# A change to a kernel

A Trainium2 kernel in Tile. Each change is traced through the code before it is run; then its result is given, and at the end why.

## The inputs

From the reference program:

~~~python
D_MODEL = 1024
BATCH = 1
SEQ = 512
DEPTH = 2
N_META = 16
CHUNK = 64
SUB = 16
RET_HEADS = 4
RET_DK = 128
RET_DV = 128
GLA_HEADS = 4
GLA_DK = 64
GLA_DV = 128
GLA_GATE_RANK = 16
GLA_TAU = 16.0
D_FF = 2816
CONV_W = 3
ROPE_BASE = 10000.0
EPS = 1e-6
RET_QK = RET_HEADS * RET_DK
RET_V = RET_HEADS * RET_DV
GLA_QK = GLA_HEADS * GLA_DK
GLA_V = GLA_HEADS * GLA_DV
D_MIX = RET_V + GLA_V
IN_SPLITS = (RET_QK, RET_QK, RET_V, RET_V, GLA_QK, GLA_QK, GLA_V, GLA_V, GLA_GATE_RANK)
IN_WIDTH = 2 * RET_QK + 2 * RET_V + 2 * GLA_QK + 2 * GLA_V + GLA_GATE_RANK
kernel_name = "hybrid_retention_gla_convffn"
_drawn_inputs = setup_inputs
def setup_inputs(seed: int = 0) -> dict:
    key = jax.random.key(seed)
    ks = jax.random.split(key, 18)
    nrm = lambda k, shape, s: jax.random.normal(k, shape, jnp.float32) * s
    gain = lambda k, shape: 1.0 + 0.02 * jax.random.normal(k, shape, jnp.float32)
    return {
        "x": nrm(ks[0], (BATCH, SEQ, D_MODEL), 1.0),
        "meta_tokens": nrm(ks[1], (N_META, D_MODEL), 1.0),
        "pre_mix_norm": gain(ks[2], (DEPTH, D_MODEL)),
        "w_in": nrm(ks[3], (DEPTH, D_MODEL, IN_WIDTH), D_MODEL ** -0.5),
        "gla_gate_w2": nrm(ks[4], (DEPTH, GLA_GATE_RANK, GLA_QK), GLA_GATE_RANK ** -0.5),
        "gla_gate_b": nrm(ks[5], (DEPTH, GLA_QK), 0.1),
        "ret_norm_w": gain(ks[6], (DEPTH, RET_V)),
        "gla_norm_w": gain(ks[7], (DEPTH, GLA_V)),
        "w_out": nrm(ks[8], (DEPTH, D_MIX, D_MODEL), D_MIX ** -0.5),
        "post_mix_norm": gain(ks[9], (DEPTH, D_MODEL)),
        "pre_ffn_norm": gain(ks[10], (DEPTH, D_MODEL)),
        "ffn_up": nrm(ks[11], (DEPTH, D_MODEL, 2 * D_FF), D_MODEL ** -0.5),
        "ffn_conv_w": nrm(ks[12], (DEPTH, CONV_W, 2 * D_FF), CONV_W ** -0.5),
        "ffn_conv_b": nrm(ks[13], (DEPTH, 2 * D_FF), 0.02),
        "ffn_down": nrm(ks[14], (DEPTH, D_FF, D_MODEL), D_FF ** -0.5),
        "post_ffn_norm": gain(ks[15], (DEPTH, D_MODEL)),
    }
def setup_inputs(seed=0):
    import zlib
    import numpy as np
    out = dict(_drawn_inputs(seed))
    spreads = {}
    factors = {'ret_norm_w': 2.885, 'gla_norm_w': 3.08, 'post_ffn_norm': 2.822}
    for name, (base, spread) in spreads.items():
        noise = np.random.default_rng([zlib.crc32(name.encode()), seed]).standard_normal(out[name].shape)
        drawn = base * np.exp(spread * noise) if base else spread * noise
        out[name] = __import__('jax').numpy.asarray(drawn.astype(out[name].dtype))
    for name, factor in factors.items():
        out[name] = (out[name] * factor).astype(out[name].dtype)
    return out
~~~

## The kernel

This version passes the check below. Parts that the changes do not touch are left out, as marked.

~~~python
import math
from contextlib import ExitStack
import concourse.bass as bass
import concourse.tile as tile
from concourse import mybir
from concourse._compat import with_exitstack
F16 = mybir.dt.float16
F32 = mybir.dt.float32
U8 = mybir.dt.uint8
AF = mybir.ActivationFunctionType
ALU = mybir.AluOpType
P = 128
NMETA = 16
SEQ = 512
L = NMETA + SEQ
D = 1024
KD = D // P
DEPTH = 2
INW = 3600
DFF = 2816
KF = DFF // P
NH = 4
EPS = 1e-6
TAU = 16.0
ROPE_BASE = 10000.0
CHUNKS = [(0, 128), (128, 128), (256, 128), (384, 128), (512, 16)]
HALF = 256
SPLIT = 232
WN = max(272, L - SPLIT)
LEVELS = [1, 2, 4, 8, 16, 32, 64]
SX = 8.0
SW = 128.0
SA = 8.0
IXW = 1.0 / (SX * SW)
IW = 1.0 / SW
TICK = 2
STAGES = 4
UNITS = 10
SLOTS = 41
AHEAD = 10
LEAD = 7
ULEAD = 5
MIX = (3, 7)
WARM = 20
IAW = 1.0 / (SA * SW)
C_RQ, C_RK, C_RV, C_RG, C_GQ, C_GK, C_GV, C_GR, C_GA = 0, 512, 1024, 1536, 2048, 2304, 2560, 3072, 3584
R_PRE, R_POST, R_PREF, R_POSTF, R_RET, R_GLA, R_GB = 0, 16, 32, 48, 64, 72, 80
NROW = 84
TILES = [("ga", 0)] + [(nm, h) for nm, n in (("gk", 2), ("gq", 2), ("gv", 4)) for h in range(n)]
TILES += [(nm, 2 * i + j) for i in range(2) for nm in ("rk", "rq", "rv") for j in range(2)]
TILES += [(nm, h) for nm in ("gr", "rg") for h in range(4)]
KPARTS = ((0, 8), (8, 8), (16, 6))
class Block:
    def __init__(self, kern, src, nk, c0, w):
        self.kern, self.src, self.nk, self.c0, self.w = kern, src, nk, c0, w
        self.unit = self.st = None
    def load(self):
        st = self.st = self.kern.stage.tile([P, self.nk, self.w], F32, tag="stage", name="st")
        self.kern.nc.sync.dma_start(st, self.src[:, self.c0 : self.c0 + self.w].rearrange("(k p) c -> p k c", p=P))
    def fetch(self):
        if self.unit is not None:
            return
        nc = self.kern.nc
        if self.st is None:
            self.load()
        st = self.st
        if self.w < 64:
            self.unit = self.kern.wpool.tile([P, self.nk, 2, self.w], F16, tag="unit", name="unit")
            u = self.unit.rearrange("p k i c -> p i k c")
        else:
            u = self.unit = self.kern.wpool.tile([P, 2, self.nk, self.w], F16, tag="unit", name="unit")
        nc.scalar.activation(u[:, 0], st, AF.Copy, scale=SW)
        nc.vector.scalar_tensor_tensor(out=u[:, 1], in0=st, scalar=SW, in1=u[:, 0], op0=ALU.mult, op1=ALU.subtract)
class Kern:
    def __init__(self, ctx, tc, a):
        self.tc, self.nc, self.a = tc, tc.nc, a
        nc = self.nc
        pool = lambda name, bufs, **kw: ctx.enter_context(tc.tile_pool(name=name, bufs=bufs, **kw))
        self.const = pool("const", 1)
        self.stage = pool("stage", STAGES)
        self.wpool = pool("wpool", UNITS)
        self.gen = pool("gen", SLOTS)
        self.small = pool("small", 4)
        self.pmm = pool("pmm", 3, space=bass.MemoryType.PSUM)
        self.pmx = pool("pmx", 5, space=bass.MemoryType.PSUM)
        self.bg = []
        self.rate = 1
    def spawn(self, gen):
        self.bg.append(gen)
    def tick(self, n=1):
        for _ in range(n):
            i = 0
            while i < len(self.bg):
                try:
                    if next(self.bg[i]) is None:
                        break
                    i += 1
                except StopIteration:
                    self.bg.pop(i)
    def finish(self, gen):
        if gen in self.bg:
            self.bg.remove(gen)
        for _ in gen:
            pass
    def drain(self):
        while self.bg:
            self.tick(TICK)
    def g(self, shape, dt=F32, name="g"):
        return self.gen.tile(shape, dt, tag="g", name=name)
    def sm(self, shape, name, dt=F32, bufs=None):
        return self.small.tile(shape, dt, tag=name, name=name, **({"bufs": bufs} if bufs else {}))
    def mm(self, shape, name="mm"):
        return self.pmm.tile(shape, F32, tag="mm", name=name)
    def mx(self, shape, name="mx"):
        return self.pmx.tile(shape, F32, tag="mx", name=name)
    def constants(self):
        nc, a, c = self.nc, self.a, self.const
        self.ident = c.tile([P, P], F32, name="ident")
        self.ones = c.tile([P, P], F32, name="ones")
        self.mhalf = c.tile([P, 8], F32, name="mhalf")
        self.par = c.tile([P, NROW], F32, name="par")
        self.pars = c.tile([P, 48], F32, name="pars")
        self.cvec = c.tile([P, 4 * 88], F32, name="cvec")
        nc.gpsimd.memset(self.ones, 1.0)
        nc.gpsimd.memset(self.mhalf, -0.5)
        nc.sync.dma_start(self.ident, a["c_ident"])
    def first_gains(self, r0):
        nc = self.nc
        pt = self.mx([P, 16], "ptc")
        nc.tensor.transpose(pt, r0[:16, :], self.ident[:16, :16])
        nc.vector.tensor_copy(self.par[:, 0:16], pt)
        nc.vector.tensor_scalar(out=self.pars[:, 0:16], in0=pt, scalar1=SX, scalar2=None, op0=ALU.mult)
    def gains(self):
        nc, a = self.nc, self.a
        rows = [self.g([P, P], F32, "rows") for i in range(5)]
        for nm, off in (("post_mix_norm", R_POST), ("pre_ffn_norm", R_PREF), ("post_ffn_norm", R_POSTF),
                        ("ret_norm_w", R_RET), ("gla_norm_w", R_GLA), ("gla_gate_b", R_GB)):
            n = 2 * a[nm].shape[1] // P
# ... lines 139 to 144 left out
        pt = self.mx([P, 512], "ptc")
# ... lines 146 to 153 left out
    def mixer_constants(self):
        nc, a, c = self.nc, self.a, self.const
        self.mask = c.tile([P, len(LEVELS), 64], U8, name="mask")
        mf = self.g([P, len(LEVELS), 64], F32, "maskf")
        nc.sync.dma_start(mf, a["c_mask"].rearrange("p (l c) -> p l c", l=len(LEVELS)))
        nc.gpsimd.tensor_copy(out=self.mask, in_=mf)
        self.decay = c.tile([P, 2, NH, 5], F32, name="decay")
        nc.sync.dma_start(self.decay, a["c_decay"])
        yield
    def tables(self):
        nc, a = self.nc, self.a
        self.cosT = self.g([P, L], F32, "cosT")
        self.sinT = self.g([P, L], F32, "sinT")
        self.tri = self.g([P, P], F32, "tri")
        nc.sync.dma_start(self.cosT, a["c_cos"])
        nc.sync.dma_start(self.sinT, a["c_sin"])
        nc.sync.dma_start(self.tri, a["c_tri"])
        yield
    def rstd(self, ss, n, scale, eps, w=P):
        nc = self.nc
        t = self.sm([P, 8], "rs_t")
        r = self.sm([P, 8], "rs_r")
        if not isinstance(eps, float):
            nc.vector.tensor_tensor(out=t[:w, :n], in0=ss, in1=eps, op=ALU.add)
        else:
            nc.vector.tensor_scalar(out=t[:w, :n], in0=ss, scalar1=scale, scalar2=eps, op0=ALU.mult, op1=ALU.add)
        nc.gpsimd.tensor_tensor(out=r[:w, :n], in0=t[:w, :n], in1=self.mhalf[:w, :n], op=ALU.pow)
        return r
    def split(self, dst, src, n0, n1):
        self.nc.scalar.activation(dst[:, 0, n0:n1], src, AF.Copy)
        self.nc.vector.tensor_tensor(out=dst[:, 1, n0:n1], in0=src, in1=dst[:, 0, n0:n1], op=ALU.subtract)
    def token_rstd(self, acc, n0, n1, out):
        nc = self.nc
        n = n1 - n0
        nk = next(i for i in range(1, 9) if n % i == 0 and n // i <= P)
        w = n // nk
        st = self.mx([P, 8], "nst")
        for i in range(nk):
            nc.tensor.matmul(st[:w, i : i + 1], acc[:, i * w : (i + 1) * w], self.ones[:, :1], start=True, stop=True)
        r = self.rstd(st[:w, :nk], nk, 1.0 / D, EPS, w)
# ... lines 194 to 199 left out
        out.append(bc)
    def sumsq(self, acc, k, src, n, last):
        nc = self.nc
        if k == 0:
            nc.scalar.activation(acc[:, :n], src, AF.Square)
        else:
            sq = self.sm([P, WN], "sq", bufs=3)
            nc.scalar.activation(sq[:, :n], src, AF.Square)
            eng = nc.vector if last else nc.gpsimd
            eng.tensor_tensor(out=acc[:, :n], in0=acc[:, :n], in1=sq[:, :n], op=ALU.add)
    def norms(self, m, acc, xh, n0, n1, rpost, rpre):
        nc = self.nc
        n = n1 - n0
# ... lines 213 to 233 left out
    def product(self, ps, units, rhs, n0, n1):
        nc = self.nc
        n = n1 - n0
        tot = len(units)
        for i, ((w, kk), x) in enumerate(zip(units, rhs)):
            nc.tensor.matmul(ps[:, :n], w[:, 0, kk, :], x[:, 0, n0:n1], start=i == 0, stop=False)
            nc.tensor.matmul(ps[:, :n], w[:, 0, kk, :], x[:, 1, n0:n1], start=False, stop=False)
            nc.tensor.matmul(ps[:, :n], w[:, 1, kk, :], x[:, 0, n0:n1], start=False, stop=i == tot - 1)
            if i % 8 == 7 and i + 1 < tot:
                self.tick(self.rate)
    def load_x(self):
        nc, a = self.nc, self.a
        self.xh = [self.g([P, 2, L], F16, "xh") for _ in range(KD)]
        self.h = self.const.tile([P, KD, L], F32, name="h")
        self.ss = self.const.tile([P, 10], F32, name="ss")
        nc.vector.memset(self.ss, 1.0)
        self.xs = []
        for t, (c0, w) in enumerate(CHUNKS):
            xt = [self.g([P, 512], F32, "xt") for _ in range(2)]
            for i in range(2):
                sl = slice(512 * i, 512 * (i + 1))
                if t == 0:
                    nc.sync.dma_start(xt[i][:NMETA, :], a["meta_tokens"][:, sl])
                    nc.sync.dma_start(xt[i][NMETA:, :], a["x"][0, : P - NMETA, sl])
                else:
                    nc.sync.dma_start(xt[i][:w, :], a["x"][0, c0 - NMETA : c0 - NMETA + w, sl])
            self.xs.append(xt)
            if t == 1:
                rows = self.g([P, P], F32, "rows")
                nc.sync.dma_start(rows[:16, :], a["pre_mix_norm"].rearrange("l (t p) -> (l t) p", p=P))
                for j in range(2):
                    self.blocks[j].load()
        for j in range(2, 4):
            self.blocks[j].load()
        return rows
    def start(self):
        nc = self.nc
        rows = self.load_x()
        first = self.const.tile([P, 8], F32, name="first")
        nc.scalar.activation(first, self.mhalf, AF.Square)
        wu = self.mx([P, P], "warm")
        for _ in range(WARM):
            nc.tensor.matmul(wu, self.ones, self.ones, start=True, stop=True)
        ys = [[self.g([P, 512], F32, "yt") for _ in range(2)] for _ in range(2)]
        for t in range(2):
            self.squares(t, ys[t])
        r = [self.row_rstd(t) for t in range(2)]
        self.first_gains(rows)
        self.blocks[0].fetch()
        for t in range(2):
            nc.scalar.activation(ys[t][0], self.xs[t][0], AF.Copy, scale=r[t][:, 0:1])
            nc.vector.tensor_scalar(out=ys[t][1], in0=self.xs[t][1], scalar1=r[t][:, 0:1], scalar2=None, op0=ALU.mult)
        self.blocks[1].fetch()
        for k in range(KD):
            self.first_part(k, ys, 0, 2, 0, HALF)
            if k in MIX:
                self.blocks[2 + MIX.index(k)].fetch()
    def squares(self, t, y):
        nc = self.nc
        w = CHUNKS[t][1]
        for i in range(2):
            x, acc = self.xs[t][i][:w], self.ss[:w, 2 * t + i : 2 * t + i + 1]
            if i:
                nc.vector.scalar_tensor_tensor(out=y[i][:w], in0=x, scalar=1.0, in1=x, op0=ALU.mult, op1=ALU.mult, accum_out=acc)
            else:
                nc.scalar.activation(y[i][:w], x, AF.Square, accum_out=acc)
    def row_rstd(self, t):
        s = self.sm([P, 1], "sst")
        self.nc.vector.tensor_tensor(out=s, in0=self.ss[:, 2 * t : 2 * t + 1], in1=self.ss[:, 2 * t + 1 : 2 * t + 2], op=ALU.add)
        return self.rstd(s, 1, 1.0 / D, EPS)
    def first_part(self, k, ys, t0, t1, n0, n1):
        nc = self.nc
        n = n1 - n0
        pt = self.mx([P, WN], "ptx")
        for t in range(t0, t1):
            c0, w = CHUNKS[t]
            nc.tensor.transpose(pt[:, c0 - n0 : c0 - n0 + w], ys[t - t0][k // 4][:w, k % 4 * P : (k % 4 + 1) * P], self.ident[:w, :w])
        gain = self.pars[:, R_PRE + k : R_PRE + k + 1]
        nc.scalar.activation(self.xh[k][:, 0, n0:n1], pt[:, :n], AF.Copy, scale=gain)
        nc.vector.scalar_tensor_tensor(out=self.xh[k][:, 1, n0:n1], in0=pt[:, :n], scalar=gain,
                                       in1=self.xh[k][:, 0, n0:n1], op0=ALU.mult, op1=ALU.subtract)
    def first_xh(self, t0, t1, n0, n1):
        nc = self.nc
        ys = []
# ... lines 318 to 330 left out
    def raw_h(self):
        nc = self.nc
        for t0, t1, n0, n1 in [(0, 2, 0, HALF), (2, 5, HALF, L)]:
            for k in range(KD):
                if k % 4 == 0:
                    yield
                pt = self.mx([P, WN], "pth")
                for t in range(t0, t1):
                    c0, w = CHUNKS[t]
                    nc.tensor.transpose(pt[:, c0 - n0 : c0 - n0 + w], self.xs[t][k // 4][:w, k % 4 * P : (k % 4 + 1) * P], self.ident[:w, :w])
                nc.scalar.activation(self.h[:, k, n0:n1], pt[:, : n1 - n0], AF.Copy)
    def plan(self):
        a = self.a
        self.blocks, self.key = [], {}
        def add(key, *args):
            self.key[key] = len(self.blocks)
            self.blocks.append(Block(self, *args))
# ... lines 348 to 364 left out
    def block(self, *key, ahead=AHEAD):
        i = self.key[key]
        for j in range(i, min(len(self.blocks), i + ahead)):
            self.blocks[j].fetch()
        return self.blocks[i].unit
    def project(self, u, evac, half, base=0):
        n0, n1 = ((base, SPLIT), (SPLIT, L))[half]
        ps = self.mm([P, WN], "pj")
        self.product(ps, [(u, k) for k in range(KD)], self.xh, n0, n1)
        evac(ps[:, : n1 - n0], n0, n1)
    def project_rank(self, u, out, half):
        nc = self.nc
        n0, n1 = ((0, SPLIT), (SPLIT, L))[half]
        ps = self.mm([P, WN], "pj")
        n = n1 - n0
        for k in range(KD):
            nc.tensor.matmul(ps[:32, :n], u[:, k, :, :], self.xh[k][:, 0, n0:n1], start=k == 0, stop=False)
            nc.tensor.matmul(ps[:16, :n], u[:, k, 0, :], self.xh[k][:, 1, n0:n1], start=False, stop=k == KD - 1)
        nc.scalar.activation(out[:, n0:n1], ps[:32, :n], AF.Copy, scale=IXW)
    def vt_evac(self, vt):
        return lambda ps, n0, n1: self.nc.scalar.activation(vt[:, n0:n1], ps, AF.Copy, scale=IXW)
    def v_natural(self, vt, ret):
        nc = self.nc
        vn = self.g([P, 4, P], F32, "vn")
        vnt = self.sm([16, P], "vnt", bufs=6)
        pt = self.mx([P, 4, P], "ptv")
        pt2 = self.mx([P, P], "ptv2")
        for j in range(4):
            nc.tensor.transpose(pt[:, j, :], vt[:, j * P : (j + 1) * P], self.ident)
        nc.tensor.transpose(pt2[:16, :], vt[:, 512:528], self.ident)
        if ret is None:
            nc.scalar.activation(vn, pt, AF.Copy)
            nc.scalar.activation(vnt, pt2[:16, :], AF.Copy)
        else:
            up = self.decay[:, 0, ret, :]
            for j in range(4):
                nc.scalar.activation(vn[:, j, :], pt[:, j, :], AF.Copy, scale=up[:, j : j + 1])
            nc.scalar.activation(vnt, pt2[:16, :], AF.Copy, scale=up[:16, 4:5])
        return lambda j: vn[:, j, :] if j < 4 else vnt
    def k_natural(self, kT):
        nc = self.nc
        kn = self.g([P, 4, P], F32, "kn")
        pt = self.mx([P, 4, P], "ptk")
        for j in range(4):
            nc.tensor.transpose(pt[:, j, :], kT[:, j * P : (j + 1) * P], self.ident)
        nc.scalar.activation(kn, pt, AF.Copy)
        return kn
    def head_out(self, intra, qT, sn, vn, wcol, gate, slot, hd):
        nc = self.nc
        ret = hd is not None
        o = self.mx([P, 4, P], "o")
        o2 = self.mx([P, P], "o2")
        for i in range(5):
            c0, wi = CHUNKS[i]
            dst = o[:, i, :] if i < 4 else o2[:wi, :]
            nc.tensor.matmul(dst, intra(i), vn(i), start=True, stop=i == 0)
            if i:
                nc.tensor.matmul(dst, qT[:, c0 : c0 + wi], sn[:, i - 1, :], start=False, stop=True)
        yield
        mv = self.sm([P, 5, 2], "mv")
        nc.gpsimd.memset(mv[:, 4, :], 1.0)
        for i in range(5):
            wi = CHUNKS[i][1]
            src = o[:, i, :] if i < 4 else o2[:wi, :]
            st = self.sm([P, 6], "bst", bufs=8)
            nc.vector.bn_stats(out=st[:wi], in_=src)
            nc.vector.bn_aggr(out=mv[:wi, i, :], in_=st[:wi])
        if ret:
            r = self.rstd(mv[:, :, 1], 5, 1.0, self.decay[:, 1, hd, :])
        else:
            q = self.sm([P, 5], "ms")
            nc.vector.tensor_tensor(out=q, in0=mv[:, :, 0], in1=mv[:, :, 0], op=ALU.mult)
            nc.vector.tensor_tensor(out=q, in0=q, in1=mv[:, :, 1], op=ALU.add)
            r = self.rstd(q, 5, 1.0, EPS * 64.0)
        yield
        on = self.g([P, 4, P], F32, "on")
        ont = self.sm([16, P], "ont", bufs=8)
        onv = lambda i: on[:, i, :] if i < 4 else ont
        for i in range(5):
            wi = CHUNKS[i][1]
            src = o[:, i, :] if i < 4 else o2[:wi, :]
            if ret:
                nc.vector.tensor_scalar(out=onv(i), in0=src, scalar1=mv[:wi, i, 0:1], scalar2=r[:wi, i : i + 1],
                                        op0=ALU.subtract, op1=ALU.mult)
            else:
                nc.vector.tensor_scalar(out=onv(i), in0=src, scalar1=r[:wi, i : i + 1], scalar2=None, op0=ALU.mult)
        while gate[0] is None:
            yield "waits"
        merged = self.merged[slot] = self.g([P, 2, L], F16, "merged")
        for t0, t1, n0, n1 in [(0, 2, 0, HALF), (2, 5, HALF, L)]:
            yield
            pt = self.mx([P, WN], "pto")
            for t in range(t0, t1):
                c0, w = CHUNKS[t]
                nc.tensor.transpose(pt[:, c0 - n0 : c0 - n0 + w], onv(t), self.ident[:w, :w])
            t = self.sm([P, WN], "tmp")
            n = n1 - n0
            nc.vector.scalar_tensor_tensor(out=t[:, :n], in0=pt[:, :n], scalar=self.par[:, wcol : wcol + 1], in1=gate[0][:, n0:n1],
                                           op0=ALU.mult, op1=ALU.mult)
            self.split(merged, t[:, :n], n0, n1)
    def rope(self, ps, dst, n0, n1):
        nc = self.nc
        n = n1 - n0
        b = self.sm([P, WN], "tmp")
        nc.vector.tensor_tensor(out=dst[:, n0:n1], in0=ps, in1=self.cosT[:, n0:n1], op=ALU.mult)
        nc.scalar.activation(b[0:64, :n], ps[64:128], AF.Copy)
        nc.scalar.activation(b[64:128, :n], ps[0:64], AF.Copy)
        nc.vector.tensor_tensor(out=b[:, :n], in0=b[:, :n], in1=self.sinT[:, n0:n1], op=ALU.mult)
        nc.gpsimd.tensor_tensor(out=dst[:, n0:n1], in0=dst[:, n0:n1], in1=b[:, :n], op=ALU.add)
    def ret_scores(self, kT, qT, res):
        nc = self.nc
        dg = self.g([P, 4, P], F32, "dgr")
        dt = self.sm([16, 16], "dgrt", bufs=4)
        ps, pst = self.mx([P, 4, P], "rs"), self.mx([P, 16], "rst")
        for c in range(4):
            nc.tensor.matmul(ps[:, c, :], kT[:, c * P : (c + 1) * P], qT[:, c * P : (c + 1) * P], start=True, stop=True)
        nc.tensor.matmul(pst[:16, :], kT[:, 512:528], qT[:, 512:528], start=True, stop=True)
        nc.vector.tensor_tensor(out=dg, in0=ps, in1=self.tri[:, None, :].to_broadcast([P, 4, P]), op=ALU.mult)
        nc.vector.tensor_tensor(out=dt, in0=pst[:16, :], in1=self.tri[:16, :16], op=ALU.mult)
        yield
        res["kn"] = self.k_natural(kT)
        res["in"] = lambda i: dg[:, i, :] if i < 4 else dt
        yield
    def ret_states(self, kn, vn, res):
        nc = self.nc
        sn = res["sn"] = self.g([P, 4, P], F32, "sn")
        ps = self.mx([P, P], "kv")
        for c in range(4):
            nc.tensor.matmul(ps, kn[:, c, :], vn(c), start=c == 0, stop=True, skip_group_check=c > 0)
            nc.scalar.activation(sn[:, c, :], ps, AF.Copy)
            if c % 2:
                yield
    def gla_states(self, kn, tot, vn, res):
        nc = self.nc
        sn = res["sn"] = self.g([P, 4, P], F32, "sn")
        ps = self.mx([P, 4, P], "kv")
        for c in range(4):
            for h in range(2):
                hs = slice(64 * h, 64 * h + 64)
                nc.tensor.matmul(ps[hs, c, :], kn[:, c, hs], vn[h](c), start=True, stop=True)
        nc.scalar.activation(sn[:, 0, :], ps[:, 0, :], AF.Copy)
        yield
        for c in range(1, 4):
            nc.vector.scalar_tensor_tensor(out=sn[:, c, :], in0=sn[:, c - 1, :], scalar=tot[:, c : c + 1], in1=ps[:, c, :], op0=ALU.mult, op1=ALU.add)
        yield
    def gla_decay(self, l, gaT, pr, res):
        nc = self.nc
        col = R_GB + 2 * l + pr
        bias = self.par[:, col : col + 1]
        nb = self.g([P, L], F32, "nl")
        e = self.g([P, L], F32, "ne")
        for n0, n1 in ((0, SPLIT), (SPLIT, L)):
            z = self.mx([P, WN], "z")
            zz = z[:, : n1 - n0]
            nc.tensor.matmul(zz, self.w2[:, pr * P : (pr + 1) * P], gaT[:, n0:n1], start=True, stop=True)
            nc.scalar.activation(e[:, n0:n1], zz, AF.Abs, bias=bias)
            nc.vector.tensor_scalar(out=nb[:, n0:n1], in0=zz, scalar1=bias, scalar2=0.0, op0=ALU.add, op1=ALU.min)
        yield
        nc.scalar.activation(e, e, AF.Exp, scale=-1.0)
        nc.scalar.activation(e, e, AF.Ln, bias=1.0)
        nc.vector.tensor_tensor(out=nb, in0=nb, in1=e, op=ALU.subtract)
        yield
        a = res["a"] = self.g([P, L], F32, "a")
        nc.scalar.activation(a, nb, AF.Exp, scale=0.25 / TAU)
        nc.scalar.activation(a, a, AF.Square)
        nc.scalar.activation(a, a, AF.Square)
        yield
    def level_scores(self, li, x, dg, dt):
        nc = self.nc
        lv = LEVELS[li]
        v = lambda t: t.rearrange("p (b two l) -> p b two l", two=2, l=lv)
        pbs = [self.mx([P, 512], "lps") for _ in range(2)]
        for c in range(5 if lv <= 8 else 4):
            c0, w = CHUNKS[c]
# ... lines 539 to 544 left out
        for h in range(2):
            pb = pbs[h]
            ps, pst = pb[:, :256].rearrange("p (c t) -> p c t", c=4), pb[:16, 256:264]
            if lv == 64:
                nc.vector.copy_predicated(dg[h][:, :, 64:128], self.mask[:, li, None, :].to_broadcast([P, 4, 64]), ps)
            else:
                o4 = dg[h].rearrange("p c (b two l) -> p c b two l", two=2, l=lv)[:, :, :, 1, :]
                m4 = self.mask[:, li, None, :].rearrange("p o (b l) -> p o b l", l=lv).to_broadcast([P, 4, 64 // lv, lv])
                nc.vector.copy_predicated(o4, m4, ps.rearrange("p c (b l) -> p c b l", l=lv))
            if lv <= 8:
                o4 = dt[:, h].rearrange("p (b two l) -> p b two l", two=2, l=lv)[:, :, 1, :]
                m4 = self.mask[:16, li, :8].rearrange("p (b l) -> p b l", l=lv)
                nc.vector.copy_predicated(o4, m4, pst.rearrange("p (b l) -> p b l", l=lv))
    def gla_scores(self, kq, a, res):
        nc = self.nc
        kT, qT = kq[:, 0, :], kq[:, 1, :]
        dg = [self.g([P, 4, P], F32, "dg") for _ in range(2)]
        dt = self.sm([16, 2, 16], "dgt", bufs=2)
        idb = self.ident[:, None, :].to_broadcast([P, 4, P])
        for h in range(2):
            hs = slice(64 * h, 64 * h + 64)
            ps = self.mx([P, 4, P], "d0")
            for c in range(4):
                nc.tensor.matmul(ps[:, c, :], kT[hs, c * P : (c + 1) * P], qT[hs, c * P : (c + 1) * P], start=True, stop=True)
            nc.vector.tensor_tensor(out=dg[h], in0=ps, in1=idb, op=ALU.mult)
            ptl = self.mx([P, 16], "ptl")
            nc.tensor.matmul(ptl[:16, :], kT[hs, 512:528], qT[hs, 512:528], start=True, stop=True)
            nc.vector.tensor_tensor(out=dt[:, h], in0=ptl[:16], in1=self.ident[:16, :16], op=ALU.mult)
        yield
        nc.vector.tensor_tensor(out=qT, in0=qT, in1=a, op=ALU.mult)
        tots = self.g([P, L], F32, "tots")
        tot, toff = a, 0
        xs = {}
        for step in range(len(LEVELS) + 1):
            if step < len(LEVELS):
                lv = LEVELS[step]
                n = L if lv <= 8 else 512
                nb = n // (2 * lv)
                v = lambda t: t.rearrange("p (b two l) -> p b two l", two=2, l=lv)
                x = xs[step] = self.g([P, 2, n], F16, "lvx")
                k0 = v(kT[:, :n])
                p0, b0, t0, l0 = [list(d) for d in k0.ap]
                both = bass.AP(tensor=k0.tensor, offset=k0.offset, ap=[p0, b0, [L + lv, 2], l0])
                nc.scalar.activation(v(x[:, 0]), both, AF.Copy)
                nc.vector.tensor_tensor(out=v(x[:, 1]), in0=both, in1=v(x[:, 0]), op=ALU.subtract)
                t2 = tot[:, : n // lv].rearrange("p (b two) -> p b two", two=2)
                nc.gpsimd.tensor_tensor(out=k0[:, :, 0, :], in0=k0[:, :, 0, :], in1=t2[:, :, 1:2].to_broadcast([P, nb, lv]), op=ALU.mult)
                q1 = v(qT[:, :n])[:, :, 1, :]
                nc.vector.tensor_tensor(out=q1, in0=q1, in1=t2[:, :, 0:1].to_broadcast([P, nb, lv]), op=ALU.mult)
                tn = tots[:, toff : toff + nb]
                toff += nb
                nc.vector.tensor_tensor(out=tn, in0=t2[:, :, 0], in1=t2[:, :, 1], op=ALU.mult)
                tot = tn
            if step > 0:
                self.level_scores(step - 1, xs.pop(step - 1), dg, dt)
            yield
        res["kn"], res["tot"] = self.k_natural(kT), tot
        res["in"] = [lambda i: dg[0][:, i, :] if i < 4 else dt[:, 0, :], lambda i: dg[1][:, i, :] if i < 4 else dt[:, 1, :]]
        yield
    def mixer(self, l):
        nc = self.nc
        self.merged = [None] * KD
        gaT = self.g([32, L], F32, "gaT")
        self.w2 = self.g([32, 256], F32, "w2")
        for i in range(2):
            nc.sync.dma_start(self.w2[16 * i : 16 * (i + 1), :], self.a["gla_gate_w2"][l])
        out, vnat, gates = {}, {}, {("gr", h): [None] for h in range(4)} | {("rg", h): [None] for h in range(4)}
        def evac(nm, h):
            def f(ps, n0, n1):
                if (nm, h) not in out:
                    out[nm, h] = self.g([P, L], F32, nm)
                    if base and nm in ("rq", "gr", "rg"):
                        nc.gpsimd.memset(out[nm, h][:, :base], 0.0)
                t = out[nm, h]
                if nm in ("rk", "rq"):
                    self.rope(ps, t, n0, n1)
                else:
                    nc.scalar.activation(t[:, n0:n1], ps, AF.Silu if nm in gates_n else AF.Copy, scale=IXW)
            return f
        base = 0 if l < DEPTH - 1 else 14
        gates_n = ("gr", "rg")
        kq = [self.gen.tile([P, 2, L], F32, tag="kq", name="kq", bufs=2) for _ in range(2)]
        for pr in range(2):
            out["gk", pr], out["gq", pr] = kq[pr][:, 0, :], kq[pr][:, 1, :]
            if base:
                nc.gpsimd.memset(kq[pr][:, 1, :base], 0.0)
        def gla(pr):
            res = {}
            yield from self.gla_decay(l, gaT, pr, res)
            yield from self.gla_scores(kq[pr], res["a"], res)
            heads = (2 * pr, 2 * pr + 1)
            while any(("gv", hd) not in vnat for hd in heads):
                yield "waits"
            yield from self.gla_states(res["kn"], res["tot"], [vnat["gv", hd] for hd in heads], res)
            for h, hd in enumerate(heads):
                hs = slice(64 * h, 64 * h + 64)
                yield from self.head_out(res["in"][h], kq[pr][hs, 1, :], res["sn"][hs], vnat["gv", hd], R_GLA + 4 * l + hd, gates["gr", hd], 4 + hd, None)
        def ret(hd):
            res = {}
            yield from self.ret_scores(out["rk", hd], out["rq", hd], res)
            while ("rv", hd) not in vnat:
                yield "waits"
            yield from self.ret_states(res["kn"], vnat["rv", hd], res)
            yield from self.head_out(res["in"], out["rq", hd], res["sn"], vnat["rv", hd], R_RET + 4 * l + hd, gates["rg", hd], hd, hd)
        def vtr(key):
            yield
            vnat[key] = self.v_natural(out[key], key[1] if key[0] == "rv" else None)
            yield
        def done(nm, h):
            if (nm, h) == ("gq", 1):
                self.spawn(gla(0))
                self.spawn(gla(1))
            elif nm in ("gv", "rv"):
                self.bg.insert(0, vtr((nm, h)))
            elif nm == "rq":
                self.spawn(ret(h))
            elif nm in gates_n:
                gates[nm, h][0] = out[nm, h]
        self.spawn(self.tables())
        self.rate = TICK
        seq = [(t, 0) for t in TILES[:LEAD]] + [(t, 1) for t in TILES[:LEAD]] + [(t, hf) for t in TILES[LEAD:] for hf in range(2)]
        for i, ((nm, h), half) in enumerate(seq):
            if i == LEAD:
                self.finish(self.later)
            if nm == "ga":
                self.project_rank(self.block(l, nm, h), gaT, half)
            else:
                self.project(self.block(l, nm, h), evac(nm, h), half, base if nm in ("rq", "gq", "gr", "rg") else 0)
# ... lines 673 to 677 left out
    def halves(self, l):
        return ((0 if l < DEPTH - 1 else 14, SPLIT), (SPLIT, L))
# ... lines 680 to 682 left out
        xh = [self.g([P, 2, L], F16, "xh") for _ in range(KD)]
        order = [4, 5, 6, 7, 0, 1, 2, 3]
        gens = []
        for n0, n1 in self.halves(l):
# ... lines 687 to 697 left out
        self.xh, self.later = xh, gens[1]
    def ffn_up(self, l):
# ... lines 700 to 703 left out
        us = {}
        def conv(u, c, col):
            ci = lambda i: 88 + (l * 3 + i) * 44 + col
            nc.scalar.activation(c[:, lo:L], u[:, 2 + lo : 2 + L], AF.Identity, scale=self.cvec[:, ci(2) : ci(2) + 1],
                                 bias=self.cvec[:, l * 44 + col : l * 44 + col + 1])
            for i in (1, 0):
                nc.vector.scalar_tensor_tensor(out=c[:, lo:L], in0=u[:, i + lo : i + L], scalar=self.cvec[:, ci(i) : ci(i) + 1],
                                               in1=c[:, lo:L], op0=ALU.mult, op1=ALU.add)
# ... lines 712 to 724 left out
        pend = []
        def finish(col):
            ca = self.g([P, L], F32, "ca")
            cg = self.g([P, L], F32, "cg")
            conv(us.pop(("upa", col)), ca, col)
            nc.scalar.activation(ca[:, lo:], ca[:, lo:], AF.Gelu_apprx_tanh)
            conv(us.pop(("upg", col)), cg, KF + col)
            flush()
            pend.append((ca, cg))
        def flush():
            while pend:
                ca, cg = pend.pop()
                nc.vector.scalar_tensor_tensor(out=cg[:, lo:], in0=ca[:, lo:], scalar=SA, in1=cg[:, lo:], op0=ALU.mult, op1=ALU.mult)
                t = self.g([P, 2, L], F16, "ffa")
                self.split(t, cg[:, lo:], lo, L)
                av.append(t)
# ... lines 741 to 758 left out
        xh = [self.g([P, 2, L], F16, "xh") for _ in range(KD)]
# ... lines 760 to 778 left out
        self.xh, self.later = xh, gens[1]
# ... lines 780 to 805 left out
        def final(t):
            s = self.sm([P, 1], "sst")
            nc.vector.tensor_tensor(out=s, in0=ss[:, 2 * t : 2 * t + 1], in1=ss[:, 2 * t + 1 : 2 * t + 2], op=ALU.add)
            r = self.rstd(s, 1, 1.0 / D, EPS)
            for i in range(2):
                nc.vector.scalar_tensor_tensor(out=ys[t][i], in0=ys[t][i], scalar=r[:, 0:1], in1=hps[t][i], op0=ALU.mult, op1=ALU.add)
                nc.sync.dma_start(self.a["out"][0, P * t : P * (t + 1), 512 * i : 512 * (i + 1)], ys[t][i])
        hps = {}
        def residual(t):
            c0 = NMETA + P * t
            hps[t] = []
            for i in range(2):
                hp = self.mx([P, 4, P], "hp")
                for k in range(4):
                    nc.tensor.transpose(hp[:, k, :], self.h[:, 4 * i + k, c0 : c0 + P], self.ident)
                hps[t].append(hp.rearrange("p a b -> p (a b)"))
                yield
# ... lines 823 to 847 left out
@with_exitstack
def hybrid_trunk(ctx: ExitStack, tc: tile.TileContext, a):
    Kern(ctx, tc, a).run()
_INS = ["x", "meta_tokens", "pre_mix_norm", "w_in", "gla_gate_w2", "gla_gate_b", "ret_norm_w", "gla_norm_w", "w_out",
# ... lines 852 to 872 left out
def kernel(**inputs):
# ... lines 874 to 878 left out
    src = {n: np.ascontiguousarray(inputs[n]) for n in _INS}
    src.update(_constants())
    for n, v in src.items():
        arrays[f"in_{n}"] = v
        a[n] = nc.dram_tensor(f"in_{n}", v.shape, mybir.dt.from_np(v.dtype), kind="ExternalInput").ap()
    a["out"] = nc.dram_tensor("out_0", (1, SEQ, D), F32, kind="ExternalOutput").ap()
# ... lines 885 to 889 left out
~~~

## The check

Each version is built for the chip and then run in the instruction-level simulator with its race detector on. The run must end, and the outputs must be finite and agree with the reference within bounds. A version can fail by a data race, a semaphore race, a deadlock, NaN or inf, wrong values, a read of memory that it has not written, or a refusal by the build. The simulator fills memory that was never written with NaN and refuses most reads of bytes that still belong to an earlier tile. Tile gives a tile its slot at its first write; tiles of one tag take their slots in the order in which the code first writes them, while other ready work may be reordered; a deadlock over slots is found when the kernel is built.

## Change 1, to the kernel above

~~~diff
--- before.py
+++ after.py
@@ -65,12 +65,14 @@
             self.load()
         st = self.st
         if self.w < 64:
-            self.unit = self.kern.wpool.tile([P, self.nk, 2, self.w], F16, tag="unit", name="unit")
-            u = self.unit.rearrange("p k i c -> p i k c")
+            self.unit = self.kern.wpool.tile([P, self.nk, 2, 2, self.w], F16, tag="unit", name="unit")
+            us = [self.unit[:, :, j].rearrange("p k i c -> p i k c") for j in range(2)]
         else:
-            u = self.unit = self.kern.wpool.tile([P, 2, self.nk, self.w], F16, tag="unit", name="unit")
-        nc.scalar.activation(u[:, 0], st, AF.Copy, scale=SW)
-        nc.vector.scalar_tensor_tensor(out=u[:, 1], in0=st, scalar=SW, in1=u[:, 0], op0=ALU.mult, op1=ALU.subtract)
+            self.unit = self.kern.wpool.tile([P, 2, self.nk, self.w], F16, tag="unit", name="unit")
+            us = [self.unit]
+        for u in us:
+            nc.scalar.activation(u[:, 0], st, AF.Copy, scale=SW)
+            nc.vector.scalar_tensor_tensor(out=u[:, 1], in0=st, scalar=SW, in1=u[:, 0], op0=ALU.mult, op1=ALU.subtract)
 class Kern:
     def __init__(self, ctx, tc, a):
         self.tc, self.nc, self.a = tc, tc.nc, a
@@ -117,7 +119,7 @@
         nc, a, c = self.nc, self.a, self.const
         self.ident = c.tile([P, P], F32, name="ident")
         self.ones = c.tile([P, P], F32, name="ones")
-        self.mhalf = c.tile([P, 8], F32, name="mhalf")
+        self.mhalf = c.tile([P, 10], F32, name="mhalf")
         self.par = c.tile([P, NROW], F32, name="par")
         self.pars = c.tile([P, 48], F32, name="pars")
         self.cvec = c.tile([P, 4 * 88], F32, name="cvec")
@@ -171,8 +173,8 @@
         yield
     def rstd(self, ss, n, scale, eps, w=P):
         nc = self.nc
-        t = self.sm([P, 8], "rs_t")
-        r = self.sm([P, 8], "rs_r")
+        t = self.sm([P, 10], "rs_t")
+        r = self.sm([P, 10], "rs_r")
         if not isinstance(eps, float):
             nc.vector.tensor_tensor(out=t[:w, :n], in0=ss, in1=eps, op=ALU.add)
         else:
@@ -269,7 +271,7 @@
     def start(self):
         nc = self.nc
         rows = self.load_x()
-        first = self.const.tile([P, 8], F32, name="first")
+        first = self.const.tile([P, 10], F32, name="first")
         nc.scalar.activation(first, self.mhalf, AF.Square)
         wu = self.mx([P, P], "warm")
         for _ in range(WARM):
@@ -378,9 +380,9 @@
         ps = self.mm([P, WN], "pj")
         n = n1 - n0
         for k in range(KD):
-            nc.tensor.matmul(ps[:32, :n], u[:, k, :, :], self.xh[k][:, 0, n0:n1], start=k == 0, stop=False)
-            nc.tensor.matmul(ps[:16, :n], u[:, k, 0, :], self.xh[k][:, 1, n0:n1], start=False, stop=k == KD - 1)
-        nc.scalar.activation(out[:, n0:n1], ps[:32, :n], AF.Copy, scale=IXW)
+            for i in range(2):
+                nc.tensor.matmul(ps[:64, :n], u[:, k].rearrange("p j i c -> p (j i c)"), self.xh[k][:, i, n0:n1], start=k + i == 0, stop=k + i == KD)
+        nc.scalar.activation(out[:, n0:n1], ps[:64, :n], AF.Copy, scale=IXW)
     def vt_evac(self, vt):
         return lambda ps, n0, n1: self.nc.scalar.activation(vt[:, n0:n1], ps, AF.Copy, scale=IXW)
     def v_natural(self, vt, ret):
@@ -409,59 +411,67 @@
             nc.tensor.transpose(pt[:, j, :], kT[:, j * P : (j + 1) * P], self.ident)
         nc.scalar.activation(kn, pt, AF.Copy)
         return kn
-    def head_out(self, intra, qT, sn, vn, wcol, gate, slot, hd):
-        nc = self.nc
-        ret = hd is not None
-        o = self.mx([P, 4, P], "o")
-        o2 = self.mx([P, P], "o2")
-        for i in range(5):
+    def head_out(self, heads):
+        nc = self.nc
+        n = len(heads)
+        os = [self.mx([P, 4, P], "o") for _ in heads]
+        o2 = self.mx([P, n, P], "o2")
+        for (intra, _, _, vn, *_), o in zip(heads, os):
+            for i in range(4):
+                nc.tensor.matmul(o[:, i, :], intra(i), vn(i), start=True, stop=i == 0)
+        for i in range(1, 5):
             c0, wi = CHUNKS[i]
-            dst = o[:, i, :] if i < 4 else o2[:wi, :]
-            nc.tensor.matmul(dst, intra(i), vn(i), start=True, stop=i == 0)
-            if i:
-                nc.tensor.matmul(dst, qT[:, c0 : c0 + wi], sn[:, i - 1, :], start=False, stop=True)
-        yield
-        mv = self.sm([P, 5, 2], "mv")
-        nc.gpsimd.memset(mv[:, 4, :], 1.0)
-        for i in range(5):
-            wi = CHUNKS[i][1]
-            src = o[:, i, :] if i < 4 else o2[:wi, :]
-            st = self.sm([P, 6], "bst", bufs=8)
-            nc.vector.bn_stats(out=st[:wi], in_=src)
-            nc.vector.bn_aggr(out=mv[:wi, i, :], in_=st[:wi])
+            for h, ((_, qT, sn, *_), o) in enumerate(zip(heads, os)):
+                dst = o[:, i, :] if i < 4 else o2[:wi, h, :]
+                nc.tensor.matmul(dst, qT[:, c0 : c0 + wi], sn[:, i - 1, :], start=i == 4, stop=i < 4)
+        for h, (intra, _, _, vn, *_) in enumerate(heads):
+            nc.tensor.matmul(o2[:16, h, :], intra(4), vn(4), start=False, stop=True)
+        src = lambda h, i: os[h][:, i, :] if i < 4 else o2[:16, h, :]
+        yield
+        mv = self.sm([P, n, 5, 2], "mv")
+        nc.gpsimd.memset(mv[:, :, 4, :], 1.0)
+        for h in range(n):
+            for i in range(5):
+                wi = CHUNKS[i][1]
+                st = self.sm([P, 6], "bst", bufs=8)
+                nc.vector.bn_stats(out=st[:wi], in_=src(h, i))
+                nc.vector.bn_aggr(out=mv[:wi, h, i, :], in_=st[:wi])
+        ret = heads[0][-1] is not None
         if ret:
-            r = self.rstd(mv[:, :, 1], 5, 1.0, self.decay[:, 1, hd, :])
+            r = self.rstd(mv[:, 0, :, 1], 5, 1.0, self.decay[:, 1, heads[0][-1], :])
         else:
-            q = self.sm([P, 5], "ms")
-            nc.vector.tensor_tensor(out=q, in0=mv[:, :, 0], in1=mv[:, :, 0], op=ALU.mult)
-            nc.vector.tensor_tensor(out=q, in0=q, in1=mv[:, :, 1], op=ALU.add)
-            r = self.rstd(q, 5, 1.0, EPS * 64.0)
-        yield
-        on = self.g([P, 4, P], F32, "on")
-        ont = self.sm([16, P], "ont", bufs=8)
-        onv = lambda i: on[:, i, :] if i < 4 else ont
-        for i in range(5):
-            wi = CHUNKS[i][1]
-            src = o[:, i, :] if i < 4 else o2[:wi, :]
-            if ret:
-                nc.vector.tensor_scalar(out=onv(i), in0=src, scalar1=mv[:wi, i, 0:1], scalar2=r[:wi, i : i + 1],
-                                        op0=ALU.subtract, op1=ALU.mult)
-            else:
-                nc.vector.tensor_scalar(out=onv(i), in0=src, scalar1=r[:wi, i : i + 1], scalar2=None, op0=ALU.mult)
-        while gate[0] is None:
-            yield "waits"
-        merged = self.merged[slot] = self.g([P, 2, L], F16, "merged")
-        for t0, t1, n0, n1 in [(0, 2, 0, HALF), (2, 5, HALF, L)]:
-            yield
-            pt = self.mx([P, WN], "pto")
-            for t in range(t0, t1):
-                c0, w = CHUNKS[t]
-                nc.tensor.transpose(pt[:, c0 - n0 : c0 - n0 + w], onv(t), self.ident[:w, :w])
-            t = self.sm([P, WN], "tmp")
-            n = n1 - n0
-            nc.vector.scalar_tensor_tensor(out=t[:, :n], in0=pt[:, :n], scalar=self.par[:, wcol : wcol + 1], in1=gate[0][:, n0:n1],
-                                           op0=ALU.mult, op1=ALU.mult)
-            self.split(merged, t[:, :n], n0, n1)
+            q = self.sm([P, n, 5], "ms")
+            nc.vector.tensor_tensor(out=q, in0=mv[:, :, :, 0], in1=mv[:, :, :, 0], op=ALU.mult)
+            nc.vector.tensor_tensor(out=q, in0=q, in1=mv[:, :, :, 1], op=ALU.add)
+            r = self.rstd(q.rearrange("p h i -> p (h i)"), 5 * n, 1.0, EPS * 64.0)
+        yield
+        onvs = []
+        for h in range(n):
+            on, ont = self.g([P, 4, P], F32, "on"), self.sm([16, P], "ont", bufs=8)
+            onvs.append((on, ont))
+            for i in range(5):
+                wi = CHUNKS[i][1]
+                to = on[:, i, :] if i < 4 else ont
+                rr = r[:wi, 5 * h + i : 5 * h + i + 1]
+                if ret:
+                    nc.vector.tensor_scalar(out=to, in0=src(h, i), scalar1=mv[:wi, h, i, 0:1], scalar2=rr, op0=ALU.subtract, op1=ALU.mult)
+                else:
+                    nc.vector.tensor_scalar(out=to, in0=src(h, i), scalar1=rr, scalar2=None, op0=ALU.mult)
+        for (on, ont), (*_, wcol, gate, slot, _) in zip(onvs, heads):
+            while gate[0] is None:
+                yield "waits"
+            merged = self.merged[slot] = self.g([P, 2, L], F16, "merged")
+            for t0, t1, n0, n1 in [(0, 2, 0, HALF), (2, 5, HALF, L)]:
+                yield
+                pt = self.mx([P, WN], "pto")
+                for t in range(t0, t1):
+                    c0, w = CHUNKS[t]
+                    nc.tensor.transpose(pt[:, c0 - n0 : c0 - n0 + w], on[:, t, :] if t < 4 else ont, self.ident[:w, :w])
+                t = self.sm([P, WN], "tmp")
+                w = n1 - n0
+                nc.vector.scalar_tensor_tensor(out=t[:, :w], in0=pt[:, :w], scalar=self.par[:, wcol : wcol + 1], in1=gate[0][:, n0:n1],
+                                               op0=ALU.mult, op1=ALU.mult)
+                self.split(merged, t[:, :w], n0, n1)
     def rope(self, ps, dst, n0, n1):
         nc = self.nc
         n = n1 - n0
@@ -507,18 +517,22 @@
         for c in range(1, 4):
             nc.vector.scalar_tensor_tensor(out=sn[:, c, :], in0=sn[:, c - 1, :], scalar=tot[:, c : c + 1], in1=ps[:, c, :], op0=ALU.mult, op1=ALU.add)
         yield
-    def gla_decay(self, l, gaT, pr, res):
-        nc = self.nc
-        col = R_GB + 2 * l + pr
-        bias = self.par[:, col : col + 1]
-        nb = self.g([P, L], F32, "nl")
-        e = self.g([P, L], F32, "ne")
+    def gate_logits(self, l, gaT):
+        nc = self.nc
+        nbs, es = [[self.g([P, L], F32, nm) for _ in range(2)] for nm in ("nl", "ne")]
         for n0, n1 in ((0, SPLIT), (SPLIT, L)):
-            z = self.mx([P, WN], "z")
-            zz = z[:, : n1 - n0]
-            nc.tensor.matmul(zz, self.w2[:, pr * P : (pr + 1) * P], gaT[:, n0:n1], start=True, stop=True)
-            nc.scalar.activation(e[:, n0:n1], zz, AF.Abs, bias=bias)
-            nc.vector.tensor_scalar(out=nb[:, n0:n1], in0=zz, scalar1=bias, scalar2=0.0, op0=ALU.add, op1=ALU.min)
+            zs = [self.mx([P, WN], "z") for _ in range(2)]
+            for pr in range(2):
+                rows = slice(32 * pr, 32 * pr + 32)
+                nc.tensor.matmul(zs[pr][:, : n1 - n0], self.w2[rows, pr * P : (pr + 1) * P], gaT[rows, n0:n1], start=True, stop=True)
+            for pr in range(2):
+                col = R_GB + 2 * l + pr
+                bias, zz = self.par[:, col : col + 1], zs[pr][:, : n1 - n0]
+                nc.scalar.activation(es[pr][:, n0:n1], zz, AF.Abs, bias=bias)
+                nc.vector.tensor_scalar(out=nbs[pr][:, n0:n1], in0=zz, scalar1=bias, scalar2=0.0, op0=ALU.add, op1=ALU.min)
+        return list(zip(nbs, es))
+    def gla_decay(self, nb, e, res):
+        nc = self.nc
         yield
         nc.scalar.activation(e, e, AF.Exp, scale=-1.0)
         nc.scalar.activation(e, e, AF.Ln, bias=1.0)
@@ -561,15 +575,15 @@
         dg = [self.g([P, 4, P], F32, "dg") for _ in range(2)]
         dt = self.sm([16, 2, 16], "dgt", bufs=2)
         idb = self.ident[:, None, :].to_broadcast([P, 4, P])
+        pss, ptl = [self.mx([P, 4, P], "d0") for _ in range(2)], self.mx([P, 2, 16], "ptl")
+        for c, (c0, w) in enumerate(CHUNKS):
+            for h in range(2):
+                hs = slice(64 * h, 64 * h + 64)
+                dst = pss[h][:, c, :] if c < 4 else ptl[:16, h, :]
+                nc.tensor.matmul(dst, kT[hs, c0 : c0 + w], qT[hs, c0 : c0 + w], start=True, stop=True)
         for h in range(2):
-            hs = slice(64 * h, 64 * h + 64)
-            ps = self.mx([P, 4, P], "d0")
-            for c in range(4):
-                nc.tensor.matmul(ps[:, c, :], kT[hs, c * P : (c + 1) * P], qT[hs, c * P : (c + 1) * P], start=True, stop=True)
-            nc.vector.tensor_tensor(out=dg[h], in0=ps, in1=idb, op=ALU.mult)
-            ptl = self.mx([P, 16], "ptl")
-            nc.tensor.matmul(ptl[:16, :], kT[hs, 512:528], qT[hs, 512:528], start=True, stop=True)
-            nc.vector.tensor_tensor(out=dt[:, h], in0=ptl[:16], in1=self.ident[:16, :16], op=ALU.mult)
+            nc.vector.tensor_tensor(out=dg[h], in0=pss[h], in1=idb, op=ALU.mult)
+        nc.vector.tensor_tensor(out=dt, in0=ptl[:16], in1=self.ident[:16, None, :16].to_broadcast([16, 2, 16]), op=ALU.mult)
         yield
         nc.vector.tensor_tensor(out=qT, in0=qT, in1=a, op=ALU.mult)
         tots = self.g([P, L], F32, "tots")
@@ -604,10 +618,11 @@
     def mixer(self, l):
         nc = self.nc
         self.merged = [None] * KD
-        gaT = self.g([32, L], F32, "gaT")
-        self.w2 = self.g([32, 256], F32, "w2")
-        for i in range(2):
+        gaT = self.g([64, L], F32, "gaT")
+        self.w2 = self.g([64, 256], F32, "w2")
+        for i in range(4):
             nc.sync.dma_start(self.w2[16 * i : 16 * (i + 1), :], self.a["gla_gate_w2"][l])
+        logits = []
         out, vnat, gates = {}, {}, {("gr", h): [None] for h in range(4)} | {("rg", h): [None] for h in range(4)}
         def evac(nm, h):
             def f(ps, n0, n1):
@@ -630,28 +645,28 @@
                 nc.gpsimd.memset(kq[pr][:, 1, :base], 0.0)
         def gla(pr):
             res = {}
-            yield from self.gla_decay(l, gaT, pr, res)
+            yield from self.gla_decay(*logits[pr], res)
             yield from self.gla_scores(kq[pr], res["a"], res)
             heads = (2 * pr, 2 * pr + 1)
             while any(("gv", hd) not in vnat for hd in heads):
                 yield "waits"
             yield from self.gla_states(res["kn"], res["tot"], [vnat["gv", hd] for hd in heads], res)
-            for h, hd in enumerate(heads):
-                hs = slice(64 * h, 64 * h + 64)
-                yield from self.head_out(res["in"][h], kq[pr][hs, 1, :], res["sn"][hs], vnat["gv", hd], R_GLA + 4 * l + hd, gates["gr", hd], 4 + hd, None)
+            yield from self.head_out([(res["in"][h], kq[pr][64 * h : 64 * h + 64, 1, :], res["sn"][64 * h : 64 * h + 64], vnat["gv", hd],
+                                       R_GLA + 4 * l + hd, gates["gr", hd], 4 + hd, None) for h, hd in enumerate(heads)])
         def ret(hd):
             res = {}
             yield from self.ret_scores(out["rk", hd], out["rq", hd], res)
             while ("rv", hd) not in vnat:
                 yield "waits"
             yield from self.ret_states(res["kn"], vnat["rv", hd], res)
-            yield from self.head_out(res["in"], out["rq", hd], res["sn"], vnat["rv", hd], R_RET + 4 * l + hd, gates["rg", hd], hd, hd)
+            yield from self.head_out([(res["in"], out["rq", hd], res["sn"], vnat["rv", hd], R_RET + 4 * l + hd, gates["rg", hd], hd, hd)])
         def vtr(key):
             yield
             vnat[key] = self.v_natural(out[key], key[1] if key[0] == "rv" else None)
             yield
         def done(nm, h):
             if (nm, h) == ("gq", 1):
+                logits.extend(self.gate_logits(l, gaT))
                 self.spawn(gla(0))
                 self.spawn(gla(1))
             elif nm in ("gv", "rv"):
~~~

### Trace

1. Hunks in order.
- `Block.fetch`: the narrow unit (tag "unit") becomes `[P, nk, 2, 2, w]`, with the hi/lo pair written twice.
- `mhalf`, `rs_t`, `rs_r`, `first`: 8 to 10 columns.
- `project_rank`: both matmuls write `ps[:64]`; new `start`/`stop`; the evacuation covers 64 rows.
- `head_out`: takes a list of heads; PSUM tiles `os[h]` and a shared `o2` `[P, n, P]` (tag "mx"); matmul order and flags change; `mv`, `q` widen.
- `gate_logits`: split out of `gla_decay`; two "z" tiles per half, 32-row operands; four "g" tiles at once.
- `gla_scores`: `pss[0..1]` and one shared `ptl` `[P, 2, 16]`; heads interleaved.
- `mixer`: `gaT`, `w2` get 64 rows; `logits` is filled in `done`.

2. `fetch`. For the "ga" block `w` = 16. Are all bytes written? `us[j]` for j = 0, 1 each get `u[:, 0]` from ScalarE and `u[:, 1]` from VectorE, so all 8×2×2×16 values are covered. The size is 1 KiB per partition, against 2×8×128×2 = 4 KiB for a wide unit, so the tag does not grow.

3. `project_rank`. The stationary operand is `[128, 64]` fp16, columns hi, lo, hi, lo. `start=k + i == 0` holds only at k=0, i=0. Does `stop=k + i == KD` hold once? k+i = 8 needs k=7, i=1, the last matmul. The group is well formed. Rows 0-31 and 32-63 each hold (hi; lo)·(xhi+xlo); the extra lo·xlo term only adds precision. `gaT` receives all 64 rows.

4. `gate_logits`. Four DMAs fill `w2` rows 0-63. For pr=1 both operands use `rows` 32:64, the same start partition. The two row tiles write `zs[0]` and `zs[1]`, two live tiles and so two banks. `bias` columns are 80+2l+pr ≤ 83 < `NROW`. `logits.extend` runs before `spawn(gla(0))`, so `logits[pr]` exists. `gaT` half 1 is entry 7 of `seq`, ("gq",1) half 1 is entry 11. The call of `done` is left out.

5. `gla_scores`. The loop runs c=0: h=0 to `pss[0][:,0]`, h=1 to `pss[1][:,0]`, and so on to c=3; those sit in separate banks. At c=4 (c0=512, w=16):
- h=0: `kT[0:64, 512:528]`, `qT[0:64, 512:528]` to `ptl[:16, 0, :]`, bytes 0-63;
- h=1: `kT[64:128, ...]`, `qT[64:128, ...]` to `ptl[:16, 1, :]`, bytes 64-127.

Both outputs lie in one tile, hence one bank, partitions 0-15, quadrant 0. The operands start at partitions 0 and 64. The Trainium skill, "TensorE: Matmul & The Clock Gate", states that the row position of a tile follows the operands' start partition and that matmuls in different row groups run concurrently. The Trainium skill, "PSUM — Partial Sum Buffer", states that different row tiles may not access one bank at the same time and that software must synchronise them. What orders these two? They are neighbours on TensorE with disjoint bytes and no reader between them. Tile gives two TensorE instructions queue order only, which does not suffice across row tiles. The removed code allocated `ptl` inside the `h` loop, one tile per head; that separation is gone. This is a bank conflict on every schedule. The values alone would be sound, since each has `start=True, stop=True` and nothing accumulates.

6. `head_out`, first loops, with n=1 (retention) or 2. For one `o` (4×128 fp32 = 2 KiB, one bank) the intra loop issues `start=True` at i=0,1,2,3. The same PSUM page states that a first matmul clears the written-bits of the whole bank on the quadrants it writes, and that a later non-first matmul overwrites where the bit is clear.
- i=0: clear, set columns 0-127.
- i=1: clear, set 128-255.
- i=2: clear, set 256-383.
- i=3: clear, set 384-511.

The second loop uses `start=i == 4`, false for i=1..3. At i=1 the bits of 128-255 are clear, so `qT·sn` overwrites the intra term. At i=2 the same happens. At i=3 the bits are set and it adds. Chunks 1 and 2 lose their intra part in all eight heads. The old code placed each `start=False` matmul directly after its own `start=True`. Three groups also stand open in one bank at once (`stop=i == 0`); `ret_states` carries a `skip_group_check` argument, but what that check refuses is not printed, so it gives no verdict.

7. `head_out`, tail, n=2. i=4, h=0: `start=True` into `o2[:16, 0, :]` from rows 0-63. h=1: `start=True` into `o2[:16, 1, :]` from rows 64-127. `o2` is 1 KiB, one bank. These are again adjacent writes from different row tiles into one bank and quadrant: a second conflict. In addition h=1 clears head 0's bits, so `matmul(o2[:16, 0, :], intra(4), vn(4), start=False)` overwrites the state term of head 0. For n=1 the pair start/accumulate is intact.

8. "mx" slots, 5 available. `head_out` for GLA holds three tiles over two yields, until the `tensor_scalar` reads. `tick` breaks after the first generator that yields `None`, so the front generator advances through those yields, unless `bg.insert(0, vtr)` comes in front, which takes two tiles: 3+2 = 5, and `vtr` releases its own after its copies. A generator ahead in the list that leaves "waits" mid-way could ask for further tiles: a second GLA `head_out` would make 6. `gla(0)` precedes `gla(1)` and both wait on different `vnat` keys; `gla(0)`'s heads 0, 1 arrive first and it reaches its gate wait with PSUM released. `gla_scores` holds three within one segment. No cycle is shown.

9. "g" slots, 41. `gate_logits` takes four tiles at once where the old order took two per pair, and two `on` tiles live together. The full live count depends on left-out parts of `mixer` and `run` and cannot be formed; a slot deadlock stays possible, not shown.

10. Statistics. `rstd(..., 5 * n)` uses 10 columns; `t`, `r`, `mhalf` have 10, and `memset(self.mhalf, -0.5)` covers the whole tile. Rows 16-127 of chunk 4 are set by `memset(mv[:, :, 4, :], 1.0)`. `rr` index 5h+i ≤ 9. `ont` has `bufs=8`: two pairs × two heads plus up to four retention heads gives 8, which fits exactly.

11. Weighing. The faults are the row-tile conflict on `ptl` (step 5), the one on `o2` (step 7), and lost partial sums (steps 6, 7). `gla(0)` is spawned at ("gq",1), before any `head_out`, and `gla_scores` is its second stage, so the `ptl` pair executes first. Wrong values, if nothing stops the run earlier, surface at the final comparison. A slot deadlock would come earlier, but it does not follow from printed lines. The forecast is failure by a PSUM bank conflict at the two `ptl[:16, h, :]` matmuls, with wrong values as the next outcome.

Verdict before the run: it fails with a data race (chance of passing: 2 in 100).

### Result

The version failed with a data race.

~~~text
PsumBankConflict: PSUM bank conflict (core 0): PE WRITE(ptl_932) and the earlier PE WRITE(ptl_932) both use PSUM bank 3, partitions 0-31, and nothing orders them: the earlier instruction is PE instruction #817 and engine PE is only synchronized with PE instructions through #774. PSUM collision: two Tensor Engine matmuls from different row tiles (stationary operands at SBUF partitions 0 and 64, tiling mode 64x32) write the same PSUM bank quadrant (partitions 0-15 and 0-15) without ordering. The PE array runs different row tiles of one tiling mode concurrently; on trn2 this is NRT error 1004 (PSUM_COLLISION) at 4 or more fp32 columns per matmul and silently wrong sums at 1-2 columns.
Prior Instruction I-941 :  PE Matmult wait:S[DVE_49]>=66 out=[dt.float32@ptl_932_set:[[32, 16], [1, 16]]] in=[dt.float32@kq_242_set+1040:[[1056, 64], [1, 16]], dt.float32@kq_242_set+512:[[1056, 64], [1, 16]]] start_tensor_calc=True stop_tensor_calc=True tile_size=(64, 32) tile_position=(0, 0) 
Current Instruction I-942 :  PE Matmult out=[dt.float32@ptl_932_set+16:[[32, 16], [1, 16]]] in=[dt.float32@kq_242_set+68624:[[1056, 64], [1, 16]], dt.float32@kq_242_set+68096:[[1056, 64], [1, 16]]] start_tensor_calc=True stop_tensor_calc=True tile_size=(64, 32) tile_position=(64, 0)  update:S[PE_49]+=2
~~~

## Trying a fix

Step 5 found this fault: I-941 and I-942 are the two `ptl[:16, h, :]` matmuls, row tiles 0 and 64 sharing bank 3, partitions 0-15 of `ptl_932`. The repair needs one bank per head there and for `o2`, plus the accumulation order of steps 6 and 7.

~~~diff
--- before.py
+++ after.py
@@ -416,16 +416,17 @@
         n = len(heads)
         os = [self.mx([P, 4, P], "o") for _ in heads]
-        o2 = self.mx([P, n, P], "o2")
-        for (intra, _, _, vn, *_), o in zip(heads, os):
-            for i in range(4):
-                nc.tensor.matmul(o[:, i, :], intra(i), vn(i), start=True, stop=i == 0)
-        for i in range(1, 5):
+        o2s = [self.mx([P, P], "o2") for _ in heads]
+        for i in range(5):
             c0, wi = CHUNKS[i]
-            for h, ((_, qT, sn, *_), o) in enumerate(zip(heads, os)):
-                dst = o[:, i, :] if i < 4 else o2[:wi, h, :]
-                nc.tensor.matmul(dst, qT[:, c0 : c0 + wi], sn[:, i - 1, :], start=i == 4, stop=i < 4)
-        for h, (intra, _, _, vn, *_) in enumerate(heads):
-            nc.tensor.matmul(o2[:16, h, :], intra(4), vn(4), start=False, stop=True)
-        src = lambda h, i: os[h][:, i, :] if i < 4 else o2[:16, h, :]
+            dsts = [os[h][:, i, :] if i < 4 else o2s[h][:wi, :] for h in range(n)]
+            for dst, (intra, _, _, vn, *_) in zip(dsts, heads):
+                nc.tensor.matmul(dst, intra(i), vn(i), start=True, stop=i == 0)
+            if i:
+                for dst, (_, qT, sn, *_) in zip(dsts, heads):
+                    nc.tensor.matmul(dst, qT[:, c0 : c0 + wi], sn[:, i - 1, :], start=False, stop=True)
+        onts = [self.sm([16, P], "ont", bufs=8) for _ in heads]
+        for h in range(n):
+            nc.vector.tensor_copy(onts[h], o2s[h][:16, :])
+        src = lambda h, i: os[h][:, i, :] if i < 4 else onts[h]
         yield
         mv = self.sm([P, n, 5, 2], "mv")
@@ -448,5 +449,5 @@
         onvs = []
         for h in range(n):
-            on, ont = self.g([P, 4, P], F32, "on"), self.sm([16, P], "ont", bufs=8)
+            on, ont = self.g([P, 4, P], F32, "on"), onts[h]
             onvs.append((on, ont))
             for i in range(5):
@@ -576,13 +577,16 @@
         dt = self.sm([16, 2, 16], "dgt", bufs=2)
         idb = self.ident[:, None, :].to_broadcast([P, 4, P])
-        pss, ptl = [self.mx([P, 4, P], "d0") for _ in range(2)], self.mx([P, 2, 16], "ptl")
-        for c, (c0, w) in enumerate(CHUNKS):
+        pss = [self.mx([P, 4, P], "d0") for _ in range(2)]
+        for c in range(4):
             for h in range(2):
                 hs = slice(64 * h, 64 * h + 64)
-                dst = pss[h][:, c, :] if c < 4 else ptl[:16, h, :]
-                nc.tensor.matmul(dst, kT[hs, c0 : c0 + w], qT[hs, c0 : c0 + w], start=True, stop=True)
+                nc.tensor.matmul(pss[h][:, c, :], kT[hs, c * P : (c + 1) * P], qT[hs, c * P : (c + 1) * P], start=True, stop=True)
         for h in range(2):
             nc.vector.tensor_tensor(out=dg[h], in0=pss[h], in1=idb, op=ALU.mult)
-        nc.vector.tensor_tensor(out=dt, in0=ptl[:16], in1=self.ident[:16, None, :16].to_broadcast([16, 2, 16]), op=ALU.mult)
+        for h in range(2):
+            hs = slice(64 * h, 64 * h + 64)
+            ptl = self.mx([P, 16], "ptl")
+            nc.tensor.matmul(ptl[:16, :], kT[hs, 512:528], qT[hs, 512:528], start=True, stop=True)
+            nc.vector.tensor_tensor(out=dt[:, h], in0=ptl[:16], in1=self.ident[:16, :16], op=ALU.mult)
         yield
         nc.vector.tensor_tensor(out=qT, in0=qT, in1=a, op=ALU.mult)
~~~

Each bank now receives one head's matmuls, and each state matmul follows its own intra matmul before the next `start=True` clears the bank's bits. GLA `head_out` briefly takes four of five "mx" slots, but the copies into `ont` leave two across yields. All eight heads of a layer fit the eight `ont` buffers, whose lives lengthen. The "g" slots taken early by `gate_logits`, and left-out lines, remain the chief risk; a pass is likelier. Chance of passing: 80 in 100.

The patched version passed the check.

The pass confirms that the conflict is gone and that four short-lived "mx" tiles, the longer `ont` lives and the "g" slots built and ran; the patched version was not run on a chip. The patch cures the fault by giving each head its own PSUM tile. The rule also allows one bank when the two writes are ordered, so the try's words that the repair needs one bank per head are too strict. It gives up the shared `ptl` and `o2` tiles, the interleaved tail scores, the single `dt` multiply, and the grouping of the intra matmuls of chunks 0 to 3 ahead of the state matmuls. The `head_out` hunks mend steps 6 and 7; no run tested them alone.

## Why change 1 failed

The deciding rule comes from the message and from the Trainium skill, "PSUM — Partial Sum Buffer": different row tiles of one tiling mode run concurrently and must not write one bank quadrant unless software orders them. The original kernel was protected by allocating `ptl` inside the `h` loop, so each head's tail had its own tile: two live tiles never share a bank, and a slot is reused only after the reads of its earlier tile.

A chip would be harmed too: 16 fp32 columns are above the 4 at which the message names error 1004.

The trace in hindsight. The forecast was right. Step 5 decided it and holds; step 11 ranked it first. The faults of steps 6 and 7 were never reached, but the patched version changes exactly those lines and has neither. The failing run reached the simulator, which settles that the build refused neither the interleaved groups (step 6) nor the slots (steps 8, 9). Step 4 rested on the left-out call of `done`, step 9 on left-out parts of `mixer` and `run`, and step 8 argued the generator order without those lines.

To carry over. When a change merges per-head PSUM tiles into one tile or interleaves heads, compare the operand start partitions of neighbouring matmuls. Writes from different row tiles of one tiling mode must not share one bank quadrant without an ordering beyond queue order, even with disjoint columns and `start=True, stop=True`.
